# Hybrid transformer layer: windowed and forget-gated attention, then a gated feed-forward block

A Trainium2 kernel in Tile, and a series of changes to it. Each change is traced through the code, then its result is given.

The kernel projects a 256 by 2048 input to queries, keys and values, attends with eight windowed pairs of heads (`swa_pair`) and eight forget-gated pairs (`fox_pair`), mixes through `w_out`, and ends with a gated convolutional feed-forward block. Operands of the large products are split into a high and a low `F32R` part, so one product takes several matmuls into PSUM banks of tags `acc` and `att`, four slots each. PE issues in program order under `manual_schedule`. Attention work is cut into `tables`, `scores`, `transposes` and `pv`, which `later` files under a tick number, and each `tick()` inside the projection loops runs what is due. Semaphores and slot waits come from the framework, and single-slot tags such as `x` and `y` in `main` are reused by successive tiles such as `scr` and `mix_sb`.

## The inputs

The reference program's inputs, by name, type and shape:

~~~text
x: float32 [1, 256, 2048]
pre_mix_g: float32 [1, 2048]
w_in: float32 [1, 2048, 4368]
b_forget: float32 [1, 16]
sinks: float32 [1, 16]
grp_swa_g: float32 [1, 1024]
grp_fox_g: float32 [1, 1024]
w_out: float32 [1, 2048, 2048]
post_mix_g: float32 [1, 2048]
pre_ffn_g: float32 [1, 2048]
w_up: float32 [1, 2048, 11264]
conv_w: float32 [1, 3, 11264]
conv_b: float32 [1, 11264]
w_down: float32 [1, 5632, 2048]
post_ffn_g: float32 [1, 2048]
~~~

## The kernel

This version passes the check below. Parts that the changes do not touch are left out, as marked.

~~~python
from contextlib import ExitStack
import concourse.bass as bass
import concourse.tile as tile
from concourse import mybir
from concourse._compat import with_exitstack
from concourse.masks import make_identity
F32 = mybir.dt.float32
F32R = mybir.dt.float32r
BF16 = mybir.dt.bfloat16
AF = mybir.ActivationFunctionType
ALU = mybir.AluOpType
AX = mybir.AxisListType
PSUM = bass.MemoryType.PSUM
DRAM = bass.MemoryType.DRAM
P = 128
S = 256
D = 2048
DFF = 5632
H = 16
KT = D // P
EPS = 1e-6
NEG = -1e30
FHALF = 22
HOLD = 6
SEVENS = (((0, 0, 1, 1, 2, 2), (0,) * 11), ((0, 0, 1, 1, 2), (0, 1, 2)))
STORED = ((0, 2, 10), (0, 0, 1), (0, 0, 3), (0, 0, 5), (1, 0, 1), (1, 0, 3), (1, 2, 0), (1, 2, 1), (1, 2, 2))
SUMS = (0, 768, 1536, 2304, None, 3328)
LOW = (14, 4, 4, 4)
ROOM = 112
@with_exitstack
def hybrid_layer(ctx: ExitStack, tc: tile.TileContext, x, pre_mix_g, w_in, b_forget, sinks,
# ... lines 32 to 38 left out
    const = ctx.enter_context(tc.tile_pool(name="const", bufs=1))
    main = ctx.enter_context(tc.tile_pool(name="main", bufs=1))
    wp = ctx.enter_context(tc.tile_pool(name="wp", bufs=4))
    small = ctx.enter_context(tc.tile_pool(name="small", bufs=4))
    ps = ctx.enter_context(tc.tile_pool(name="ps", bufs=1, space=PSUM))
    small.tile([P, ROOM], F32, tag="room", bufs=1, name="room")
    ctx.enter_context(tc.manual_schedule(engines={mybir.EngineType.PE}))
    def bank(tag="acc"):
        return ps.tile([P, 512], F32, tag=tag, bufs=4, name="bank_" + tag)
    now, todo = [0], {}
    def tick():
        now[0] += 1
        for f in todo.pop(now[0], []):
            f()
    def later(n, f):
        todo.setdefault(now[0] + n, []).append(f)
    UNIT = 1024
    WB = 5
    loaded_last = [None]
    def w_load(src, a, c, pin=False, raw=None, after=False):
        if raw is None:
            raw = wp.tile([P, UNIT], F32, tag="raw", bufs=5, name="raw")
# ... lines 61 to 68 left out
    def w_parts(n, keep=None, held=True):
        if keep and keep[0] is None:
            return keep[1]
        if keep:
            hi, lo = [keep[0].tile([P, UNIT], F32R, tag="h" + x, bufs=keep[1], name="w" + x)
                      for x in ("hi", "lo")]
            return hi[:, :n], lo[:, :n]
        pair = wp.tile([P, 2 * UNIT + 128], F32R, tag="pair", bufs=WB, name="wpair")
# ... lines 77 to 80 left out
        return pair[:, hi:hi + n], pair[:, UNIT + lo:UNIT + lo + n]
    def w_high(unit, keep=None, held=True):
        raw, a, c = unit
        n = a * c
        hi, lo = w_parts(n, keep, held)
        act.copy(hi, raw[:, :n])
        def low():
            dve.tensor_tensor(lo, raw[:, :n], hi.bitcast(F32), op=ALU.subtract)
        return [x.rearrange("p (a c) -> p a c", a=a) for x in (hi, lo)], low
# ... lines 90 to 106 left out
    def w_unit(src, a, c, keep=None):
        return w_split(w_load(src, a, c), keep=keep, held=False)
    def w_rows(w, k0, a, c0, c):
        return w[k0 * P:(k0 + a) * P, c0:c0 + c].rearrange("(a p) c -> p a c", p=P)
    ident = const.tile([P, P], F32, tag="ident", name="ident")
    make_identity(nc, ident)
    ones = const.tile([P, P], F32, tag="ones", name="ones")
    pool.memset(ones, 1.0)
    mhalf = const.tile([P, 16], F32, tag="mhalf", name="mhalf")[:, 0:1]
    pool.memset(mhalf, -0.5)
    gpre = const.tile([16, P], F32, tag="gpre", name="gpre")
    act.dma_start(gpre, pre_mix_g.rearrange("o (a p) -> (o a) p", p=P))
    const.tile([P, 112], F32, tag="room", name="room")
    x_in = main.tile([P, 2, D], F32, tag="x", name="x_in")
    xv = xf.rearrange("(t p) c -> p t c", p=P)
    first = [[], []]
    head = wp.tile([P, UNIT], F32, tag="raw", bufs=5, name="raw")
# ... lines 124 to 131 left out
    def first_load(c):
        cs = slice(c * 512, (c + 1) * 512)
        tc.keep_in_program_order(sp.dma_start(x_in[:, :, cs], xv[:, :, cs]))
        for i, c0 in enumerate((1024, 0)):
            first[i].append(w_load(w_rows(w_in, c * 4, 4, c0, 256), 4, 256, True))
    first_load(1)
    junk = main.tile([P, 512], BF16, tag="junk", bufs=1, name="junk")
    dve.memset(junk, 0.0)
    warm = bank()
    def warm_up(n):
        for i in range(n):
            pe.matmul(warm, junk[:, 0:P], junk, start=True, stop=True)
    warm_up(6)
    gcol = const.tile([P, 48], F32, tag="gcol", name="gcol")
# ... lines 146 to 148 left out
    def rstd_of(ssq, n, out_tag):
        v = small.tile([P, 1], F32, tag="rv", name="rv")
        dve.tensor_scalar(v, ssq, 1.0 / n, EPS, op0=ALU.mult, op1=ALU.add)
        r = small.tile([P, 1], F32, tag=out_tag, bufs=2, name=out_tag)
        pool.tensor_tensor(r, v, mhalf, op=ALU.pow)
        return r
    hT = main.tile([P, KT, 512], F32R, tag="hT", name="hT")
# ... lines 156 to 167 left out
    def diag_of(r):
        dg = small.tile([P, P], F32, tag="diag", bufs=2, name="diag")
        dve.tensor_scalar(dg, ident, r, None, op0=ALU.mult)
        return dg
    def row_of(dgs, bk):
        for t, dg in enumerate(dgs):
            pe.matmul(bk[:, t * P:(t + 1) * P], ones, dg, start=True, stop=True)
        return bk[:, 0:256]
    def unit_T(parts, u, banks, ticks=True, halves=False):
        hi, lo = parts
        def high(a):
            kt = u * 4 + a
            for m, b in enumerate(banks):
                pe.matmul(b, hi[:, a, m * P:(m + 1) * P], hT[:, kt, 0:512], start=(kt == 0),
                          stop=(kt == KT - 1))
        def low(a):
            for m, b in enumerate(banks):
                pe.matmul(b[:, 256:512], lo[:, a, m * P:(m + 1) * P],
                          hT[:, u * 4 + a, 0:256], start=False, stop=False)
# ... lines 187 to 202 left out
        def get(u):
            if u not in parts:
                parts[u] = w_split(w_load(w_rows(w, u * 4, 4, c0, 256), 4, 256))
            return parts[u]
# ... lines 207 to 224 left out
    LONG = ((0, 1), (0, 1, 2, 3), (2, 3))
    def proj_S(w, c0, b, runs, ready=None):
        parts, begun = {}, []
        last = ((len(runs) - 1) % 2, KT - 1)
        def get(u):
            if u not in parts:
                parts[u] = w_split(w_load(w_rows(w, u * 4, 4, c0, 256), 4, 256),
                                   held=(16, 80 if parts or runs[0] else 120))
            return parts[u]
        for n, us in enumerate(runs):
            low = n % 2
            for u in us:
                ws = (ready[u] if ready else get(u))[low]
                for a in range(4):
                    kt = u * 4 + a
                    for m in range(2):
                        for i in range(2 - low):
                            pe.matmul(b[:, m * 256:(m + 1) * 256], ws[:, a, m * P:(m + 1) * P],
                                      hT[:, kt, i * 256:(i + 1) * 256], start=not begun,
                                      stop=last == (low, kt) and m == 1 and i == 1 - low,
                                      skip_group_check=True)
                            begun.append(kt)
                tick()
    LATE = ((), (0,), (0, 1), (1, 2, 3), (2, 3))
    def both(x, n):
        return x.unsqueeze(1).to_broadcast([P, 2, n])
    def mm3(b, lhs, t, hi, lo, cols, first, last):
        h, l = lhs[:, t * P:(t + 1) * P], lhs[:, 256 + t * P:256 + (t + 1) * P]
        for i, (a, r) in enumerate(((h, hi), (h, lo), (l, hi))):
            pe.matmul(b, a, r[:, cols], start=(first and i == 0), stop=(last and i == 2))
    def behind(made, first):
        tc.add_manual_dep(
            made.ins, first.ins.name,
            mybir.DependencyInfo(mybir.DependencyClass.NoSync, mybir.DependencyReason.DATA),
            reason="order")
    def split(hi, lo, src):
        high = act.copy(hi, src)
        dve.tensor_tensor(lo, src, hi.bitcast(F32), op=ALU.subtract)
        return high
    with tc.tile_pool(name="mixp", bufs=1) as mp:
        oT = [mp.tile([P, 512], F32R, tag="oT", bufs=16, name=f"oT{j}") for j in range(16)]
        sqs = mp.tile([P, 2, S], F32, tag="sqs", name="sqs")
        att = tc.tile_pool(name="att", bufs=1)
        ap = att.__enter__()
        rpre, dpre = [], []
        sqx = [small.tile([P, 4], F32, tag=f"sqx{t}", bufs=1, name=f"sqx{t}") for t in range(2)]
        def x_part(c, k2s, tag="att"):
            srcs = []
            for k2 in k2s:
                for j in range(2):
# ... lines 275 to 277 left out
                    for t in range(2):
                        pe.transpose(tb[:, j * 256 + t * P:j * 256 + (t + 1) * P],
                                     x_in[:, t, kt * P:(kt + 1) * P], ident)
                    srcs.append((kt, tb[:, j * 256:(j + 1) * 256]))
            to_T(srcs, 0, 256, 0, True)
        squares = [(c, t) for c in range(4) for t in range(2)]
        def x_square(n):
            for _ in range(n):
                c, t = squares.pop(0)
                tc.keep_in_program_order(
                    act.activation(junk, x_in[:, t, c * 512:(c + 1) * 512], AF.Square,
                                   accum_out=sqx[t][:, c:c + 1]))
        scr = main.tile([P, 2 * D], F32, tag="y", name="scr")
        rowk, rowq, dist, u0, u1 = (scr[:, i * 256:(i + 1) * 256] for i in range(5))
        rot = [0]
        def scratch():
            rot[0] += 1
            i = 6 + rot[0] % 10
            return scr[:, i * 256:(i + 1) * 256]
        def rows_pre():
            rb = row_of(dpre, bank("att"))
            dve.tensor_copy(rowk, rb)
            act.activation(rowq, rb, AF.Copy, scale=0.125)
        begun = w_parts(UNIT)
        tc.keep_in_program_order(dve.tensor_copy(begun[0][:, 0:512], head[:, 0:512]))
# ... lines 303 to 306 left out
        for u in range(4):
            if u:
                parts = w_split(first[0][u], True)
            else:
                parts = w_split(first[0][u], True, begun=begun,
                                between=lambda: x_part(0, (1,), "acc"))
            if u < 2:
                first_load(u + 2)
            unit_T(parts, u, bkv, False, u == 0)
            if u:
                x_square((2, 3, 2)[u - 1])
            parts = w_split(first[1][u], True)
            if u == 0:
                x_square(1)
            if u < 3:
                x_part(u + 1, (0, 1))
            else:
                for t in range(2):
                    st = small.tile([P, 1], F32, tag="st", name="st")
                    dve.tensor_reduce(st, sqx[t], axis=AX.X, op=ALU.add)
                    rpre.append(rstd_of(st, D, f"rpre{t}"))
                    dpre.append(diag_of(rpre[t]))
                later(2, rows_pre)
            unit_T(parts, u, bq0)
        gst = const.tile([32, P], F32, tag="gpre", name="gst")
# ... lines 332 to 334 left out
        bfb = const.tile([P, H], F32, tag="bfb", name="bfb")
        sp.dma_start(bfb, b_forget[0].partition_broadcast(P))
        snk = const.tile([P, H], F32, tag="snk", name="snk")
        sp.dma_start(snk, sinks[0].partition_broadcast(P))
        nsnk = const.tile([P, H], F32, tag="nsnk", name="nsnk")
        pool.tensor_scalar(nsnk, snk, -1.0, None, op0=ALU.mult)
        def gains():
            gb2 = bank("att")
            pe.transpose(gb2[:, :32], gst, ident[:32, :32])
            dve.tensor_copy(gcol[:, 16:48], gb2[:, :32])
        later(9, gains)
        pool.iota(dist, pattern=[[-1, 256]], base=P, channel_multiplier=1,
                  allow_small_or_imprecise_dtypes=True)
        pool.affine_select(out=dist, in_=dist, compare_op=ALU.is_ge, fill=-NEG, base=P,
                           pattern=[[-1, 256]], channel_multiplier=1)
        pool.affine_select(out=dist, in_=dist, compare_op=ALU.is_ge, fill=-NEG, base=-1,
                           pattern=[[1, 256]], channel_multiplier=-1)
        for u, base in ((u0, 0), (u1, -P)):
            pool.memset(u, 1.0)
            pool.affine_select(out=u, in_=u, compare_op=ALU.is_ge, fill=0.0, base=base,
                               pattern=[[1, 256]], channel_multiplier=-1)
        vpa = ap.tile([P, 2, 2, P], F32R, tag="vpa", name="vpa")
        vpb = main.tile([P, 2, H, P], F32R, tag="x", name="vpb")
        NK = 3
        keys = ap.tile([P, 2 * NK, S], F32R, tag="keys", name="keys")
        khi, klo = ([keys[:, i + n, :] for i in range(NK)] for n in (0, NK))
        halves = slice(0, 64), slice(64, 128)
        c_dram = tc.dram_tile([H, S], F32, name="c_dram")
        def evac_sum(b, dst, row):
            c = scratch()
            act.copy(c, b[:, 256:512])
            dve.tensor_tensor(dst, b[:, 0:256], c, op=ALU.add)
            pool.tensor_tensor(dst, dst, row, op=ALU.mult)
        def q_pair(b):
            q = scratch()
            evac_sum(b, q, rowq)
            qh = ap.tile([P, 256], F32R, tag="qh", bufs=6, name="qh")
            ql = ap.tile([P, 256], F32R, tag="ql", bufs=6, name="ql")
            split(qh, ql, q)
            return qh, ql
        def k_pair(b, i):
            k = scratch()
            evac_sum(b, k, rowk)
            split(khi[i], klo[i], k)
        tiles = (1, slice(0, 256)), (0, slice(256, 384))
        def attend(j, q, ki, values, table, h0, sink, at):
            qh, ql = q
            kh, kl = khi[ki], klo[ki]
            st = {}
            def scores():
                p = st["p"]
                sb = [bank("att") for _ in range(2)]
                passes = ((qh, kh), (ql, kh), (qh, kl))
                for cs, t, nk in ((slice(0, 256), 1, 256), (slice(256, 384), 0, P)):
                    for n, (a, b) in enumerate(passes):
                        for e, r in enumerate(halves):
                            pe.matmul(sb[e][:, cs], a[r, t * P:(t + 1) * P], b[r, 0:nk],
                                      start=(n == 0), stop=(n == 2))
                nm = small.tile([P, 2, 2], F32, tag="nm", name="nm")
                for t, cs in tiles:
                    for e in range(2):
                        dve.tensor_tensor_reduce(
                            p[:, e, cs], sb[e][:, cs], p[:, e, cs], -1.0,
                            nsnk[:, h0 + e:h0 + e + 1] if sink else -NEG,
                            ALU.add, ALU.min, nm[:, t, e:e + 1])
                rs = small.tile([P, 2, 2], F32, tag="rs", name="rs")
                if sink:
                    es = small.tile([P, 2, 2], F32, tag="es", name="es")
# ... lines 403 to 405 left out
                for t, cs in tiles:
                    for e in range(2):
                        act.activation(p[:, e, cs], p[:, e, cs], AF.Exp, bias=nm[:, t, e:e + 1],
                                       scale=-1.0, accum_out=rs[:, t, e:e + 1])
                if sink:
                    dve.tensor_tensor(rs, rs, es, op=ALU.add)
                dve.reciprocal(rs, rs)
                for t, cs in tiles:
                    for e in range(2):
                        dve.tensor_scalar(p[:, e, cs], p[:, e, cs], rs[:, t, e:e + 1], None,
                                          op0=ALU.mult)
            def transposes():
                p = st["p"]
                st["h"] = ap.tile([P, 2, 384], F32R, tag="ph", name="ph")
                st["l"] = ap.tile([P, 2, 384], F32R, tag="pl", name="pl")
                for e in range(2):
                    pb = bank("att")
                    for i, c in enumerate((256, 0, P)):
                        pe.transpose(pb[:, i * P:(i + 1) * P], p[:, e, c:c + P], ident)
                    split(st["h"][:, e, :], st["l"][:, e, :], pb[:, :384])
            def pv():
                ph, pl = st["h"], st["l"]
                o = bank("att")
                ov = o.rearrange("p (e q) -> p e q", e=2)
                for e, to in ((slice(0, 2), ov),) if sink else ((0, ov[:, 0]), (1, ov[:, 1])):
                    for n, (t, x) in enumerate(((0, ph), (0, pl), (1, ph), (1, pl))):
                        pe.matmul(to[..., P * t:256], values(e, t),
                                  x[:, e, 256 * t:256 + P * t], start=(n == 0), stop=(n == 3))
                sq = ap.tile([P, 256], F32, tag="sqo", bufs=1, name="sqo")
                half = ap.tile([64, 512], F32, tag="half", bufs=1, name="half")
                act.copy(half, o[64:128, :])
                ob = scratch() if sink else ap.tile([P, 256], F32, tag="ob", bufs=1, name="ob")
                for e in range(2):
                    cs = slice(e * 256, (e + 1) * 256)
                    dve.tensor_tensor(ob[e * 64:(e + 1) * 64, :], o[0:64, cs], half[:, cs],
                                      op=ALU.add)
                g = gcol[:, 32 + j:33 + j]
                hi, lo = oT[j][:, 0:256], oT[j][:, 256:512]
                act.activation(hi, ob, AF.Copy, scale=g)
                act.activation(sq, ob, AF.Square)
                dve.scalar_tensor_tensor(lo, ob, g, hi.bitcast(F32), op0=ALU.mult,
                                         op1=ALU.subtract)
                acc = sqs[:, j // 8, :]
                if j % 8 == 0:
                    pool.tensor_copy(acc, sq)
                else:
                    pool.tensor_tensor(acc, acc, sq, op=ALU.add)
            def tables():
                st["p"] = ap.tile([P, 2, 384], F32, tag="p", bufs=2, name="p")
                table(st["p"])
            for n, f in zip((max(at[0] - 3, 1),) + at, (tables, scores, transposes, pv)):
                later(n, f)
        def swa_pair(p, q, at):
            def table(t):
                for e in range(2):
                    slope = 2.0 ** (-8.0 * (2 * p + e + 1) / H)
                    pool.tensor_scalar(t[:, e, 0:256], dist, -slope, None, op0=ALU.mult)
                    pool.tensor_scalar(t[:, e, 256:384], dist[:, P:256], -slope, None,
                                       op0=ALU.mult)
            attend(p, q, p // 4, lambda e, t: vpa[:, t, p // 4, :], table, 2 * p, True, at)
        cq = ap.tile([P, 2, H], F32, tag="cq", name="cq")
        def fox_pair(p, q, ki, at):
            def table(t):
                cb = ap.tile([P, 2, 256], F32, tag="cb", bufs=2, name="cb")
                sp.dma_start(cb.rearrange("p e k -> p (e k)"),
                             c_dram[2 * p:2 * p + 2, :].rearrange("e k -> (e k)")
                             .partition_broadcast(P))
                for e in range(2):
                    h = 2 * p + e
                    pool.tensor_scalar(t[:, e, 0:256], cb[:, e, :], -1.0, cq[:, 1, h:h + 1],
                                       op0=ALU.mult, op1=ALU.add)
                    pool.tensor_scalar(t[:, e, 256:384], cb[:, e, 0:P], -1.0, cq[:, 0, h:h + 1],
                                       op0=ALU.mult, op1=ALU.add)
                v = t[:, :, P:384]
                pool.affine_select(out=v, in_=v, compare_op=ALU.is_ge, fill=NEG, base=0,
                                   pattern=[[0, 4], [-1, P]], channel_multiplier=1)
            attend(8 + p, q, ki, lambda e, t: vpb[:, t, 2 * p + e, :], table, 2 * p, False, at)
        def stages(n, m, more=0):
            return n, n + 4 + 4 * m, n + 8 + 4 * m + more
        def kv_a():
            k32 = scratch()
            evac_sum(bkv[0], k32, rowk)
            ksw = scratch()
            sp.dma_start(ksw[64:128, :], k32[0:64, :])
            sp.dma_start(ksw[0:64, :], k32[64:128, :])
            for i, (e_src, o_src) in enumerate(((k32, ksw), (ksw, k32))):
                for r, src in zip(halves, (e_src, o_src)):
                    split(khi[i][r, :], klo[i][r, :], src[r, :])
            v32 = scratch()
            evac_sum(bkv[1], v32, rowk)
            def v_T():
                vb = bank("att")
                for t in range(2):
                    pe.transpose(vb[:, t * P:(t + 1) * P], v32[:, t * P:(t + 1) * P], ident)
                vv = vb[:, :256].rearrange("p (t k d) -> p t k d", t=2, k=2)
                split(vpa[:, :, :, 0:64], vpa[:, :, :, 64:128], vv)
            later(3, v_T)
        kv_a()
        for g in range(4):
# ... lines 505 to 509 left out
            for m in range(2):
                swa_pair(2 * g + m, q_pair(b2[m]), stages(6 + 8 * g, m))
        z = ap.tile([P, 2, H], F32, tag="z", name="z")
        for p0, npair, cols in ((0, 3, 384), (3, 3, 384), (6, 2, 272)):
            b2 = [bank(), bank()]
            c0 = 3328 + p0 * P
            per = 3 if cols == 272 else 2
            for k0 in range(0, KT, per):
                na = min(per, KT - k0)
                hi, lo = w_unit(w_rows(w_in, k0, na, c0, cols), na, cols)
                for a in range(na):
                    kt = k0 + a
                    for t, b in enumerate(b2):
                        mm3(b[:, :cols], hT[:, kt, 0:512], t, hi[:, a, :], lo[:, a, :],
                            slice(0, cols), kt == 0, kt == KT - 1)
                    if kt % 4 != 0:
                        tick()
            for t, b in enumerate(b2):
                bv = b[:, :npair * P].rearrange("p (h c) -> p h c", c=64)
                heads = slice(2 * p0, 2 * (p0 + npair))
                vh, vl = vpb[:, t, heads, 0:64], vpb[:, t, heads, 64:128]
                act.activation(vh, bv, AF.Copy, scale=rpre[t])
                dve.scalar_tensor_tensor(vl, bv, rpre[t], vh.bitcast(F32), op0=ALU.mult,
                                         op1=ALU.subtract)
                if cols == 272:
                    dve.scalar_tensor_tensor(z[:, t, :], b[:, 256:272], rpre[t], bfb,
                                             op0=ALU.mult, op1=ALU.add)
        az = ap.tile([P, 2, H], F32, tag="az", name="az")
        act.activation(az, z, AF.Abs)
        act.activation(az, az, AF.Exp, scale=-1.0)
        act.activation(az, az, AF.Ln, bias=1.0)
        lf = ap.tile([P, 2, H], F32, tag="lf", name="lf")
        dve.scalar_tensor_tensor(lf, z, 0.0, az, op0=ALU.min, op1=ALU.subtract)
        def cumsum():
            cb0 = bank("att")
            pe.matmul(cb0[:H, 0:256], lf[:, 0, :], u0, start=True, stop=False)
            pe.matmul(cb0[:H, 0:256], lf[:, 1, :], u1, start=False, stop=True)
            cT = scr[0:H, 1280:1536]
            dve.tensor_copy(cT, cb0[:H, 0:256])
            sp.dma_start(c_dram, cT)
            cb1 = bank("att")
            pe.matmul(cb1[:, 0:H], u0[:, 0:P], lf[:, 0, :], start=True, stop=True)
            pe.matmul(cb1[:, H:2 * H], u0[:, P:256], lf[:, 0, :], start=True, stop=False)
            pe.matmul(cb1[:, H:2 * H], u1[:, P:256], lf[:, 1, :], start=False, stop=True)
            dve.tensor_copy(cq, cb1[:, 0:2 * H].rearrange("p (t h) -> p t h", t=2))
        later(7, cumsum)
        def group_rstd(i, into):
            gbk = bank("att")
            for t in range(2):
                pe.matmul(gbk[:, t:t + 1], sqs[:, i, t * P:(t + 1) * P], ones[:, 0:1],
                          start=True, stop=True)
            for t in range(2):
                into.append(rstd_of(gbk[:, t:t + 1], 1024, f"rg{i}{t}"))
        rstd_a, rstd_b = [], []
        later(18, lambda: group_rstd(0, rstd_a))
        for g in range(4):
            bq = [bank(), bank()]
            proj_T(w_in, 1280 + g * 256, bq)
            qs = [q_pair(b) for b in bq]
            bk = [bank(), bank()]
            proj_T(w_in, 2304 + g * 256, bk)
            for m in range(2):
                ki = (2 * g + m + 2) % NK
                k_pair(bk[m], ki)
                fox_pair(2 * g + m, qs[m], ki, stages(5, m, 1))
        later(stages(5, 1, 1)[2] + 5, lambda: group_rstd(1, rstd_b))
        mix_sb = main.tile([P, 2, D], F32, tag="y", name="mix_sb")
        mix = [[mix_sb[:, t, n * 512:(n + 1) * 512] for n in range(4)] for t in range(2)]
        def out_half(half, evac, chunks):
            for n in chunks:
                b2 = [bank(), bank()]
                for u in range(4):
                    hi, lo = w_unit(w_rows(w_out, half * 8 + u * 2, 2, n * 512, 512), 2, 512)
                    for a in range(2):
                        k = u * 2 + a
                        for t in range(2):
                            mm3(b2[t], oT[half * 8 + k], t, hi[:, a, :], lo[:, a, :],
                                slice(0, 512), k == 0, k == 7)
                        tick()
                for t, b in enumerate(b2):
                    evac(t, n, b)
        def evac_a(t, n, b):
            act.activation(mix[t][n], b, AF.Copy, scale=rstd_a[t])
        out_half(0, evac_a, range(4))
        att.__exit__(None, None, None)
        hold = tc.tile_pool(name="hold", bufs=1)
        hp = hold.__enter__()
        gbc = hp.tile([P, D], F32, tag="gbc", name="gbc_mix")
        sp.dma_start(gbc, post_mix_g[0].partition_broadcast(P))
        x_sb = main.tile([P, 2, D], F32, tag="x", name="x_sb")
        for t in range(2):
            sp.dma_start(x_sb[:, t, :], xf[t * P:(t + 1) * P, :])
        msq = [small.tile([P, 5], F32, tag=f"msq{t}", bufs=1, name=f"msq{t}") for t in range(2)]
        def evac_b(t, n, b, h=None):
            i, cs = (n, slice(0, 512)) if h is None else (4 if h else n,
                                                          slice(h * 256, h * 256 + 256))
            m = mix[t][n][:, cs]
            dve.scalar_tensor_tensor(m, b[:, cs], rstd_b[t], m, op0=ALU.mult, op1=ALU.add)
            act.activation(junk[:, cs], m, AF.Square, accum_out=msq[t][:, i:i + 1])
            pool.tensor_tensor(m, m, gbc[:, n * 512:(n + 1) * 512][:, cs], op=ALU.mult)
        out_half(1, evac_b, range(2))
        hT2 = main.tile([P, KT, 512], F32R, tag="hT", name="hT2")
        hT = hT2
        dffn, rmix = [], []
        sq2 = [small.tile([P, 4], F32, tag=f"sqm{t}", bufs=1, name=f"sqm{t}") for t in range(2)]
        def mix_rstd(t):
            st = small.tile([P, 1], F32, tag="st", name="st_m")
            dve.tensor_reduce(st, msq[t][:, 0:4 + t], axis=AX.X, op=ALU.add)
            rmix.append(rstd_of(st, D, f"rmix{t}"))
        def residual(t, n):
            xs = x_sb[:, t, n * 512:(n + 1) * 512]
            dve.scalar_tensor_tensor(xs, mix[t][n], rmix[t], xs, op0=ALU.mult, op1=ALU.add)
        def turn(t, n):
            tb = bank("att")
            for j in range(4):
                c = n * 512 + j * P
                pe.transpose(tb[:, j * P:(j + 1) * P], x_sb[:, t, c:c + P], ident)
            kts = [(n * 4 + j, tb[:, j * P:(j + 1) * P]) for j in range(4)]
            def high():
                for kt, b in kts:
                    act.activation(hT[:, kt, t * P:(t + 1) * P], b, AF.Copy,
                                   scale=gcol[:, 16 + kt:17 + kt])
            def low(some=slice(0, 4)):
                for kt, b in kts[some]:
                    dve.scalar_tensor_tensor(hT[:, kt, 256 + t * P:256 + (t + 1) * P], b,
                                             gcol[:, 16 + kt:17 + kt],
                                             hT[:, kt, t * P:(t + 1) * P].bitcast(F32),
                                             op0=ALU.mult, op1=ALU.subtract)
            return high, low
        def x_squares(t):
            for n in range(4):
                act.activation(junk, x_sb[:, t, n * 512:(n + 1) * 512], AF.Square,
                               accum_out=sq2[t][:, n:n + 1])
        def out_cols(n, t, cs):
            b = bank()
            for k, hi, lo in kept[n]:
                mm3(b[:, cs], oT[8 + k], t, hi, lo, cs, k == 0, k == 7)
            return b
        order = tc.manual_schedule(engines={mybir.EngineType.Activation, mybir.EngineType.DVE,
                                            mybir.EngineType.Pool})
        order.__enter__()
        whole = slice(0, 512)
        kept = {2: [], 3: []}
        pieces = []
# ... lines 654 to 665 left out
        def gate_unit(u):
            (hi, lo), low = w_high(w_load(w_rows(w_up, u * 4, 4, 0, 256), 4, 256))
            gate.extend((hi[:, i, :], lo[:, i, :]) for i in range(4))
            return low
# ... lines 670 to 681 left out
        for _, low in turns:
            low()
        evac_b(1, 2, out_cols(2, 1, slice(0, 256)), 0)
        lows[1]()
        turns = [turn(0, 2), turn(0, 3)]
        for high, _ in turns:
            high()
        turns[0][1]()
        evac_b(1, 2, out_cols(2, 1, slice(256, 512)), 1)
        turns[1][1](slice(0, 2))
        x_squares(0)
        mix_rstd(1)
        turns[1][1](slice(2, 4))
        for n in range(4):
            residual(1, n)
        hold.__exit__(None, None, None)
    with tc.tile_pool(name="ffn", bufs=1) as fp:
        cst = fp.tile([P, 512], F32, tag="s", name="cst")[0:88, :].rearrange("p (k c) -> p k c", k=4)
# ... lines 700 to 702 left out
        cw = fp.tile([P, 4, 88], F32, tag="cw", name="cw")
        rowf = fp.tile([P, 256], F32, tag="rowf", name="rowf")
        def ffn_tables():
            for t in range(2):
                st2 = small.tile([P, 1], F32, tag="st", name="st_x")
                dve.tensor_reduce(st2, sq2[t], axis=AX.X, op=ALU.add)
                dffn.append(diag_of(rstd_of(st2, D, f"rffn{t}")))
            def rows():
                cbk = bank("att")
                for k in range(4):
                    pe.transpose(cbk[:, k * 88:(k + 1) * 88], cst[:, k, :], ident[:88, :88])
                dve.tensor_copy(cw.rearrange("p k c -> p (k c)"), cbk[:, :352])
                dve.tensor_copy(rowf, row_of(dffn, bank("att")))
            return rows
        NU = 2
        ubuf = [fp.tile([P, 2, 258], F32, tag=f"u{i}", name=f"u{i}") for i in range(NU)]
        for u in ubuf:
            pool.memset(u[:, :, 0:2], 0.0)
        fp.tile([P, 16], F32, tag="gap", name="gap")
        cnt = [0]
        x_dram = tc.dram_tile([2 * P, D], F32, name="x_dram")
        def rows_of(b):
            u = ubuf[cnt[0] % NU]
            cnt[0] += 1
            if type(b) is list:
                for m, x in enumerate(b):
                    c = fp.tile([P, 256], F32, tag="cs", bufs=1, name="cs")
# ... lines 730 to 752 left out
                def load(j=j, b=b):
                    b.append(room())
                    for a in range(2):
                        tc.keep_in_program_order(
                            sp.dma_start(b[0][:, 2 * a:2 * a + 2, :], src[:, a, :, j]))
                def add(b=b):
                    x = b[0]
                    for y, p, q in ((x[:, 0:2], x[:, 0:2], x[:, 1:4:2]),
                                    (x[:, 3], x[:, 3], x[:, 0]), (x[:, 2], x[:, 2], x[:, 3])):
                        tc.keep_in_program_order(dve.tensor_tensor(y, p, q, op=ALU.add))
                def store(j=j, b=b):
                    tc.keep_in_program_order(sp.dma_start(t[:, :, j], b[0]))
# ... lines 765 to 769 left out
            def v(x, t):
                return x.rearrange("p (h t c) -> p h t c", h=2, t=2)[:, :, t, :]
            def each(kts):
                for kt in kts:
                    for m, b in enumerate(banks):
                        yield kt, b, slice(m * P, (m + 1) * P)
            def gate_high(t, *kts):
                for kt, b, ms in each(range(*kts)):
                    pe.matmul(v(b, t), gate[kt][0][:, ms], v(hT[:, kt, 0:512], t),
                              start=(t == 0 and kt == 0), stop=False)
            def gate_low(u):
                for kt, b, ms in each(range(u * 4, u * 4 + 4)):
                    pe.matmul(b[:, 256:512], gate[kt][1][:, ms], hT[:, kt, 0:256],
                              start=False, stop=(kt == KT - 1))
# ... lines 784 to 799 left out
        ysq = [small.tile([P, 5], F32, tag=f"ysq{t}", bufs=1, name=f"ysq{t}") for t in range(2)]
        gbf = None
        def g_tile(j):
            return fp.tile([P, 512], F32R, tag="G", bufs=FHALF, name=f"G{j}")[:, 0:512]
        G = [[g_tile(j) for j in range(FHALF)], []]
# ... lines 805 to 807 left out
        def sums_at(half, u):
            at, w = SUMS[min(u, 5)], 384 if u < least[half] or u > 5 else 512
            if not sums:
                sums.extend([main.tile([P, 4096], F32R, tag="x", name="sums"),
                             fp.tile([P, UNIT], F32R, tag="gb1", name="more")])
# ... lines 813 to 817 left out
        def parts_of(half, k, t):
            return G[half][k][:, t * P:(t + 1) * P], G[half][k][:, 256 + t * P:256 + (t + 1) * P]
        def sums_of(half, u):
            w, hi, lo = sums_at(half, u)
            x = [(hi[:, i:i + P], lo[:, i:i + P]) for i in range(0, w, P)]
            return x if w == 512 else x + [parts_of(half, u * 2, 1)]
        kept_sums = {}
        def late_sums(u):
            v = kept_sums[u]
            if u == FHALF // 2 - 1:
                sums.append(fp.tile([P, UNIT], F32R, tag="gb2", name="late"))
# ... lines 829 to 845 left out
        def products(b, held, hi, lo, opened, closes=False):
            for i, (x, r) in enumerate(((held[0], hi), (held[0], lo), (held[1], hi))):
                pe.matmul(b, x, r, start=b not in opened and not i,
                          stop=closes and i == 2)
            opened.append(b)
        latest = [None]
        def split_into(dst, src, n):
            hi, lo = (x[:, :n * 512] for x in dst)
            latest[0] = split(hi, lo, src[:, :n * 512])
            return [(hi[:, i:i + 512], lo[:, i:i + 512]) for i in range(0, n * 512, 512)]
        def add(top, low, first=None):
            b11, b12, b21, b22 = (x[:, i:i + 512] for x in (top, low) for i in (0, 512))
            for y, p, q in ((b11, b11, b12), (b12, b12, b22), (b22, b22, b11), (b21, b21, b22)):
                made = dve.tensor_tensor(y, p, q, op=ALU.add)
                if first and y is b11:
                    behind(made, first)
        def room_of(early, tag, bufs, name):
            if early:
                return early.pop(0)
            return tag and fp.tile([P, UNIT], F32, tag=tag, bufs=bufs, name=name)
# ... lines 866 to 899 left out
        def four(half, n, u, pair, opened):
            hi, lo = w_unit(w_rows(w_down, half * FHALF + u * 2, 2, n * 512, 512), 2, 512)
            for i in range(2):
                for t in range(2):
                    products(pair[t], parts_of(half, u * 2 + i, t), hi[:, i, :], lo[:, i, :], opened,
                             u == FHALF // 2 - 1 and i == 1)
        def fold(half, n, a, c, d, f):
# ... lines 907 to 914 left out
            else:
                s = fp.tile([P, 512], F32, tag="s", name="s")
# ... lines 917 to 925 left out
        def gated(us, c0, yy):
            gates = []
            for m, u in enumerate(us):
                gates.append(conv(u, c0 // P + m, yy[:, m, :]))
            return gates
        def gelu(gates):
            for y in gates:
                act.activation(y, y, AF.Gelu_apprx_tanh)
        def valued(us, c0, yy, gates):
            ys = [conv(u, 44 + c0 // P + m, yy[:, 2 + m, :]) for m, u in enumerate(us)]
            for y, x in zip(ys, gates):
                dve.tensor_tensor(y, y, x, op=ALU.mult)
            return ys
        def sums_of_y(half, g, ys):
            s = fp.tile([P, 512], F32, tag="s", name="s")
# ... lines 941 to 949 left out
        def split_G(half, g, m, y):
            gt = G[half][g * 2 + m]
            split(gt[:, 0:256], gt[:, 256:512], y)
        def split_sums(half, g, s):
            w, *parts = sums_at(half, g)
            split(*parts, s[:, :w])
        def keep_sums(g, s):
            x = fp.tile([P, UNIT], F32R, tag="gb2", name="late")
# ... lines 958 to 962 left out
        def joined():
# ... lines 964 to 981 left out
            def load():
                if wanted:
                    loaded.append(w_load(*wanted.pop(0)))
            def unit(held=False):
                x = w_split(loaded.pop(0), held=held)
                load()
                return x
            def held_unit(u):
                return unit((16, 80 if u else 120))
            def rows(u):
                return [w_load(w_rows(w_down, u * 2 + i, 1, 1024, 1024), 1, 1024,
                               raw=fp.tile([P, UNIT], F32, tag=f"gb{2 - 2 * i}", name=x),
                               after=not u and not i)[0]
                        for i, x in enumerate(("top", "low"))]
            def begin(u, w11, w21, w22):
                products(a, parts_of(0, u * 2, 0), *w11, opened, u == final)
                products(b, parts_of(0, u * 2 + 1, 0), *w21, opened, u == final)
                products(e, sums_of(0, u)[2], *w22, opened, u == final)
# ... lines 1000 to 1005 left out
            def two(x, n):
                hi, lo = (v.rearrange("p a c -> p (a c)") for v in x)
                return [(hi[:, i:i + 512], lo[:, i:i + 512]) for i in range(0, n * 512, 512)]
# ... lines 1009 to 1015 left out
            for g in range(steps + 1):
# ... lines 1017 to 1057 left out
                yy = fp.tile([P, 4, 256], F32, tag="yy", bufs=2, name="yy")
# ... lines 1059 to 1081 left out
        for half in range(2):
# ... lines 1083 to 1086 left out
            for g in range(0 if half else FHALF // 2):
# ... lines 1088 to 1097 left out
                yy = fp.tile([P, 4, 256], F32, tag="yy", bufs=2, name="yy")
# ... lines 1099 to 1114 left out
                if not g:
                    four_of = main.tile([P, 4, 4, 256], F32, tag="y", name="staged")
# ... lines 1117 to 1121 left out
            if half == 1:
                rest = main.tile([P, KT, 512], F32R, tag="hT", name="rest")
# ... lines 1124 to 1126 left out
            if not half:
                four_of = main.tile([P, 4, UNIT], F32, tag="y", name="early")
                early = [four_of[:, i] for i in range(4)]
            for n in (0, 2) if half else (0,):
# ... lines 1131 to 1136 left out
                for i in range(FHALF // 2 - len(at)):
# ... lines 1138 to 1148 left out
                    if not half and i == 0:
                        early.clear()
                        y_sb = main.tile([P, 2, D], F32, tag="y", name="y_sb")
# ... lines 1152 to 1155 left out
                    if i == max((0, *at)):
                        if gains:
                            past = small.tile([P, 1], F32, tag="ry", bufs=2, name="past")
# ... lines 1159 to 1169 left out
                if half and not tail:
                    gbf = [fp.tile([P, UNIT], F32, tag=f"gb{i}", name=f"gbc_ffn{i}")
# ... lines 1172 to 1181 left out
        def before_last(t, n):
            st = small.tile([P, 1], F32, tag="st", name="st_y")
            dve.tensor_reduce(st, ysq[t][:, 0:n], axis=AX.X, op=ALU.add)
            v = small.tile([P, 1], F32, tag="rv", name="rv")
            dve.tensor_scalar(v, st, EPS, None, op0=ALU.add)
            return v
        def rstd_y(t, n, v):
            v2 = small.tile([P, 1], F32, tag="rv", name="rv")
            dve.tensor_tensor(v2, ysq[t][:, n:n + 1], v, op=ALU.add)
            r = small.tile([P, 1], F32, tag="ry", bufs=2, name="ry")
            pool.tensor_tensor(r, v2, mhalf, op=ALU.pow)
            return r
        def square(t, i, b, cs):
            act.activation(junk[:, cs], b[:, cs], AF.Square, scale=D ** -0.5,
                           accum_out=ysq[t][:, i:i + 1])
        def gained(ys, b, cs):
            dve.tensor_tensor(ys, b[:, cs], gbf[1][:, 512:][:, cs], op=ALU.mult)
        def finish(t, cs, r, q, y=None):
            dve.scalar_tensor_tensor(y_sb[:, t, cs], y_sb[:, t, cs] if y is None else y, r,
                                     x_sb[:, t, cs], op0=ALU.mult, op1=ALU.add)
            q.dma_start(of[t * P:(t + 1) * P, cs], y_sb[:, t, cs])
# ... lines 1203 to 1217 left out
        x_sb = main.tile([P, 2, D], F32, tag="x", name="x_end")
# ... lines 1219 to 1230 left out
        last = fp.tile([P, 256], F32, tag="cs", bufs=1, name="last")
# ... lines 1232 to 1249 left out
_INS = ['x', 'pre_mix_g', 'w_in', 'b_forget', 'sinks', 'grp_swa_g', 'grp_fox_g', 'w_out',
        'post_mix_g', 'pre_ffn_g', 'w_up', 'conv_w', 'conv_b', 'w_down', 'post_ffn_g']
_OUTS = [((1, 256, 2048), 'float32')]
def kernel(**inputs):
# ... lines 1254 to 1260 left out
    for name in _INS:
        a = _np.ascontiguousarray(inputs[name])
        arrays[f"in_{name}_dram"] = a
        args.append(nc.dram_tensor(f"in_{name}_dram", a.shape, _mybir.dt.from_np(a.dtype), kind="ExternalInput").ap())
    for i, (shape, dtype) in enumerate(_OUTS):
        dt = _mybir.dt.from_np(_np.dtype(dtype))
        args.append(nc.dram_tensor(f"out_{i}_dram", shape, dt, kind="ExternalOutput").ap())
# ... lines 1268 to 1273 left out
~~~

## The check

Each version is built for the chip and then run in the instruction-level simulator with its race detector on. The run must end, and the outputs must be finite and agree with the reference within bounds. A version can fail by a data race (a PSUM bank conflict among them), a semaphore race, a deadlock, NaN or inf, wrong values, a read of memory that it has not written, or a refusal by the build. The simulator fills memory that was never written with NaN and refuses most reads of bytes that still belong to an earlier tile. Tile gives a tile its slot at its first write; tiles of one tag take their slots in the order in which the code first writes them, while other ready work may be reordered; a deadlock over slots is found when the kernel is built.

## Change 1, to the kernel above

~~~diff
--- before.py
+++ after.py
@@ -571,8 +571,8 @@
             for m in range(2):
                 ki = (2 * g + m + 2) % NK
                 k_pair(bk[m], ki)
-                fox_pair(2 * g + m, qs[m], ki, stages(5, m, 1))
-        later(stages(5, 1, 1)[2] + 5, lambda: group_rstd(1, rstd_b))
+                fox_pair(2 * g + m, qs[m], ki, stages(5, m))
+        later(stages(5, 1)[2] + 5, lambda: group_rstd(1, rstd_b))
         mix_sb = main.tile([P, 2, D], F32, tag="y", name="mix_sb")
         mix = [[mix_sb[:, t, n * 512:(n + 1) * 512] for n in range(4)] for t in range(2)]
         def out_half(half, evac, chunks):
~~~

The change runs each fox pair's `pv` one tick earlier, and the `group_rstd(1, rstd_b)` call one tick earlier with it. Two things are to be checked: whether `pv` of one pair still reads `ph` and `pl` before the next pair's `transposes` take their single slots, and whether `group_rstd` still follows the last `pv` that adds into `sqs`.

Both `fox_pair` calls of a group run at one value of `now[0]`, with no `tick()` between them. `stages(5, 0)` gives 5, 9, 13 and `stages(5, 1)` gives 5, 13, 17, so `pv` of the first pair and `transposes` of the second share tick 13. `later` appends, the first pair's `attend` ran first, and `tick` calls the list in order. The matmuls that read `ph` and `pl` therefore stand on PE ahead of the second pair's transposes, and `split` writes the new tiles after them. Each `pv` is now four ticks behind its own `transposes`. Across groups only `pv` moves, towards the front, so it falls behind no `transposes` it preceded.

After the loop `now[0]` is unchanged, so `group_rstd` is filed at 17 + 5 = 22, five ticks behind the last `pv`. `out_half(0, evac_a, range(4))` supplies 4 × 4 × 2 = 32 ticks, which covers both. The matmuls on `sqs` depend on the last `pool.tensor_tensor(acc, acc, sq, op=ALU.add)`, and `rstd_b` is filled before `out_half(1, evac_b, range(2))`.

Verdict: it passes the check.

Result: the version passed the check.

## Change 2, to the kernel above

~~~diff
--- before.py
+++ after.py
@@ -427,24 +427,35 @@
                 ph, pl = st["h"], st["l"]
                 o = bank("att")
                 ov = o.rearrange("p (e q) -> p e q", e=2)
-                for e, to in ((slice(0, 2), ov),) if sink else ((0, ov[:, 0]), (1, ov[:, 1])):
-                    for n, (t, x) in enumerate(((0, ph), (0, pl), (1, ph), (1, pl))):
-                        pe.matmul(to[..., P * t:256], values(e, t),
-                                  x[:, e, 256 * t:256 + P * t], start=(n == 0), stop=(n == 3))
+                passes = ((0, ph), (0, pl)) if sink else ((0, ph), (1, ph), (0, pl))
+                for n, (hl, p) in enumerate(passes):
+                    pe.matmul(ov, values(hl, 0), p[:, :, 0:256], start=(n == 0), stop=False)
+                for n, (hl, p) in enumerate(passes):
+                    pe.matmul(ov[:, :, P:256], values(hl, 1), p[:, :, 256:384], start=False,
+                              stop=(n == len(passes) - 1))
                 sq = ap.tile([P, 256], F32, tag="sqo", bufs=1, name="sqo")
-                half = ap.tile([64, 512], F32, tag="half", bufs=1, name="half")
-                act.copy(half, o[64:128, :])
-                ob = scratch() if sink else ap.tile([P, 256], F32, tag="ob", bufs=1, name="ob")
-                for e in range(2):
-                    cs = slice(e * 256, (e + 1) * 256)
-                    dve.tensor_tensor(ob[e * 64:(e + 1) * 64, :], o[0:64, cs], half[:, cs],
-                                      op=ALU.add)
-                g = gcol[:, 32 + j:33 + j]
-                hi, lo = oT[j][:, 0:256], oT[j][:, 256:512]
-                act.activation(hi, ob, AF.Copy, scale=g)
-                act.activation(sq, ob, AF.Square)
-                dve.scalar_tensor_tensor(lo, ob, g, hi.bitcast(F32), op0=ALU.mult,
-                                         op1=ALU.subtract)
+                if sink:
+                    half = ap.tile([64, 512], F32, tag="half", bufs=1, name="half")
+                    act.copy(half, o[64:128, :])
+                    ob = scratch()
+                    for e in range(2):
+                        cs = slice(e * 256, (e + 1) * 256)
+                        dve.tensor_tensor(ob[e * 64:(e + 1) * 64, :], o[0:64, cs], half[:, cs],
+                                          op=ALU.add)
+                    g = gcol[:, 32 + j:33 + j]
+                    hi, lo = oT[j][:, 0:256], oT[j][:, 256:512]
+                    act.activation(hi, ob, AF.Copy, scale=g)
+                    act.activation(sq, ob, AF.Square)
+                    dve.scalar_tensor_tensor(lo, ob, g, hi.bitcast(F32), op0=ALU.mult,
+                                             op1=ALU.subtract)
+                for e in () if sink else range(2):
+                    r = slice(e * 64, (e + 1) * 64)
+                    g = gcol[r, 32 + j:33 + j]
+                    hi, lo = oT[j][r, 0:256], oT[j][r, 256:512]
+                    act.activation(hi, ov[r, e, :], AF.Copy, scale=g)
+                    act.activation(sq[r, :], ov[r, e, :], AF.Square)
+                    dve.scalar_tensor_tensor(lo, ov[r, e, :], g, hi.bitcast(F32), op0=ALU.mult,
+                                             op1=ALU.subtract)
                 acc = sqs[:, j // 8, :]
                 if j % 8 == 0:
                     pool.tensor_copy(acc, sq)
~~~

The change makes `pv` multiply both heads in one matmul for either kind of pair, and evacuates fox results directly from `o` by partition halves. Two things are to be checked: whether `values(hl, t)` from `fox_pair` returns the high or low part of both heads' values, and whether one `start` per bank leaves every column of `ov` correctly accumulated.

`fox_pair` still passes `lambda e, t: vpb[:, t, 2 * p + e, :]`, and `vh` and `vl` fill columns 0:64 and 64:128 of each head. So `values(0, t)` is head 2p with both parts, and `values(1, t)` is head 2p+1 with both parts. The passes `((0, ph), (1, ph), (0, pl))` take them as high and low parts of a pair. In column block `e`, rows 0:64 of `ov` become `ph` plus `pl` times the high part of head 2p, plus `ph` times the high part of head 2p+1. Rows 64:128 hold the same with low parts.

The single `start` matmul writes all 512 columns on 128 partitions. By the Trainium skill's page "PSUM — Partial Sum Buffer" later matmuls without it add, so columns 0:128 of a fox head sum three products and 128:256 six. That place holds.

The evacuation copies `ov[0:64, 0, :]`, with the other head mixed in, and `ov[64:128, 1, :]`, which holds only low parts. All eight tiles `oT[8]` to `oT[15]` are wrong, `sqs` with them, and `out_half(1, ...)` carries them to the output.

Verdict: it gives wrong values.

Result: the version gave wrong values.

~~~text
output 0 (1, 256, 2048): relative error 5.651e-01 (under 2e-2 is asked for); farthest at (0, 146, 1245): -2.965294361114502 for 1.6642463207244873
~~~

## Change 3, on top of change 1

~~~diff
--- before.py
+++ after.py
@@ -354,7 +354,7 @@
             pool.affine_select(out=u, in_=u, compare_op=ALU.is_ge, fill=0.0, base=base,
                                pattern=[[1, 256]], channel_multiplier=-1)
         vpa = ap.tile([P, 2, 2, P], F32R, tag="vpa", name="vpa")
-        vpb = main.tile([P, 2, H, P], F32R, tag="x", name="vpb")
+        vpb = main.tile([P, 2, 2, 8, P], F32R, tag="x", name="vpb")
         NK = 3
         keys = ap.tile([P, 2 * NK, S], F32R, tag="keys", name="keys")
         khi, klo = ([keys[:, i + n, :] for i in range(NK)] for n in (0, NK))
@@ -462,7 +462,7 @@
                     pool.tensor_scalar(t[:, e, 0:256], dist, -slope, None, op0=ALU.mult)
                     pool.tensor_scalar(t[:, e, 256:384], dist[:, P:256], -slope, None,
                                        op0=ALU.mult)
-            attend(p, q, p // 4, lambda e, t: vpa[:, t, p // 4, :], table, 2 * p, True, at)
+            attend(p, q, p // 4, lambda hl, t: vpa[:, t, p // 4, :], table, 2 * p, True, at)
         cq = ap.tile([P, 2, H], F32, tag="cq", name="cq")
         def fox_pair(p, q, ki, at):
             def table(t):
@@ -479,9 +479,9 @@
                 v = t[:, :, P:384]
                 pool.affine_select(out=v, in_=v, compare_op=ALU.is_ge, fill=NEG, base=0,
                                    pattern=[[0, 4], [-1, P]], channel_multiplier=1)
-            attend(8 + p, q, ki, lambda e, t: vpb[:, t, 2 * p + e, :], table, 2 * p, False, at)
-        def stages(n, m, more=0):
-            return n, n + 4 + 4 * m, n + 8 + 4 * m + more
+            attend(8 + p, q, ki, lambda hl, t: vpb[:, hl, t, p, :], table, 2 * p, False, at)
+        def stages(n, m):
+            return n, n + 4 + 4 * m, n + 8 + 4 * m
         def kv_a():
             k32 = scratch()
             evac_sum(bkv[0], k32, rowk)
@@ -525,9 +525,8 @@
                     if kt % 4 != 0:
                         tick()
             for t, b in enumerate(b2):
-                bv = b[:, :npair * P].rearrange("p (h c) -> p h c", c=64)
-                heads = slice(2 * p0, 2 * (p0 + npair))
-                vh, vl = vpb[:, t, heads, 0:64], vpb[:, t, heads, 64:128]
+                bv = b[:, :npair * P].rearrange("p (j c) -> p j c", c=P)
+                vh, vl = vpb[:, 0, t, p0:p0 + npair, :], vpb[:, 1, t, p0:p0 + npair, :]
                 act.activation(vh, bv, AF.Copy, scale=rpre[t])
                 dve.scalar_tensor_tensor(vl, bv, rpre[t], vh.bitcast(F32), op0=ALU.mult,
                                          op1=ALU.subtract)
~~~

The change re-lays `vpb` by high or low part, row tile and pair, indexes it with `hl` in `fox_pair`, and drops `more` from `stages`. Two things are to be checked: whether the first argument that `pv` passes to `values` means high or low part, and whether the `vh` and `vl` writes fill every `vpb` slice read, in matching column order.

`pv` is untouched: for a fox pair it loops `((0, ov[:, 0]), (1, ov[:, 1]))` and calls `values(e, t)`, where `e` also picks the probabilities in `x[:, e, ...]`. The first argument is the head of the pair. The new lambda reads it as `hl`, so head 0 multiplies `vpb[:, 0, t, p, :]`, the high parts of both heads, and head 1 multiplies `vpb[:, 1, t, p, :]`, the low parts of both.

The writes cover pairs 0 to 2, 3 to 5 and 6 to 7, for both `t` and both parts, and each 128-column block keeps head 2p before head 2p+1, as the projection columns run. Every slice read is filled, in matching order.

The fault is in the sum that follows. `ob[e * 64:(e + 1) * 64, :]` adds rows 0:64 and 64:128 of `o`, once the high and low part of one head. Now rows 0:64 of `ob` get head 0's probabilities times the high values of two different heads added together, and rows 64:128 get only the small low remainders. `oT[8]` to `oT[15]` are wrong, and `out_half(1, ...)` brings wrong values to the output.

Verdict: it gives wrong values.

Result: the version gave wrong values.

~~~text
output 0 (1, 256, 2048): relative error 5.651e-01 (under 2e-2 is asked for); farthest at (0, 146, 1245): -2.965240478515625 for 1.6642463207244873
~~~

## Change 4, to the kernel above

~~~diff
--- before.py
+++ after.py
@@ -434,7 +434,7 @@
                 sq = ap.tile([P, 256], F32, tag="sqo", bufs=1, name="sqo")
                 half = ap.tile([64, 512], F32, tag="half", bufs=1, name="half")
                 act.copy(half, o[64:128, :])
-                ob = scratch() if sink else ap.tile([P, 256], F32, tag="ob", bufs=1, name="ob")
+                ob = scratch()
                 for e in range(2):
                     cs = slice(e * 256, (e + 1) * 256)
                     dve.tensor_tensor(ob[e * 64:(e + 1) * 64, :], o[0:64, cs], half[:, cs],
~~~

The change takes `ob` in `pv` from `scratch()` for fox pairs too, in place of a dedicated tile in `ap`. Two things are to be checked: whether each slice's ten-step rotation leaves `ob` intact until its last read in `pv`, and whether every fox `pv` has finished with `scr` before `mix_sb`, of the same tag `y`, is first written.

`scratch()` hands out slices 6 to 15 of `scr`. In `pv` two `dve.tensor_tensor` fill `ob`, and two `act.activation` and one `dve.scalar_tensor_tensor` read it, with no other `scratch()` call between. The slice comes round ten calls later, and its next writer is ordered behind those reads, so `ob` stays intact.

The last group's `stages(5, m, 1)` files `pv` 14 and 18 ticks ahead. Those ticks come from `out_half(0, evac_a, range(4))`, eight per chunk. `evac_a` of chunk 0 stands after tick 8 and is the first write of `mix_sb`. Tag `y` has one slot, and `scr` keeps it until both `pv` calls have used `ob`. Chunks 0 and 1 hold the four `acc` banks, and chunk 2's first `mm3`, before tick 17, needs a fifth.

PE issues in program order, so the matmuls of tick 18's `pv` stand behind that `mm3`. The `mm3` waits for a bank, the bank for `evac_a`, `evac_a` for the slot of `scr`, and `scr` for that `pv`. The circle is closed and the build deadlocks.

Verdict: it deadlocks.

Result: the version deadlocked.

~~~text
DeadlockException: Deadlock detected!
Tile x_sb_3410 (needed by I-3411, InstDMACopy from kernel.py::601) is waiting for a slot of tag 'x' of pool 'main' (bufs=1); all of that tag's slots are held by vpb_434.
Tile mix_sb_2944 (needed by I-3111, InstActivation from kernel.py::592) is waiting for a slot of tag 'y' of pool 'main' (bufs=1); all of that tag's slots are held by scr_137.
Tile bank_acc_3231 (needed by I-3238, InstMatmult from kernel.py::254) is waiting for a slot of tag 'acc' of pool 'ps' (bufs=4); all of that tag's slots are held by bank_acc_2945, bank_acc_2946, bank_acc_3113, bank_acc_3114.
Tile wpair_3353 (needed by I-3354, InstTensorCopy from kernel.py::100) is waiting for a slot of tag 'pair' of pool 'wp' (bufs=5); all of that tag's slots are held by wpair_3235, wpair_3270, wpair_3287, wpair_3304, wpair_3336.
[cut]
~~~
